# A change to a kernel

A Trainium2 kernel in raw Bass for eight cores. Each change is traced through the code before it is run; then its result is given, and at the end why.

## The inputs

From the reference program:

~~~python
D_MODEL = 1024
BATCH = 8
SEQ = 2048
DEPTH = 4
DEC_BATCH = 8
DEC_SEQ = 64
PAST_LEN = 1024
CHUNK = 64
D_MIX = D_MODEL
D_POOL = D_MIX // 2
D_CONV = D_MIX - D_POOL
POOL_WINDOWS = (2, 4, 8, 16)
N_POOL_GROUPS = len(POOL_WINDOWS)
POOL_GROUP = D_POOL // N_POOL_GROUPS
POOL_STATE = max(POOL_WINDOWS) - 1
N_CONV_HEADS = 8
CONV_HEAD = D_CONV // N_CONV_HEADS
CONV_WIDTH = 3
D_FF = ((8 * D_MODEL // 3 + 127) // 128) * 128
D_IN = D_POOL + 3 * D_CONV
EPS = 1e-6
kernel_name = "hybrid_pool_shortconv_streaming_encoder_step"
def setup_inputs(seed: int = 0) -> dict:
    key = jax.random.key(seed)
    ks = jax.random.split(key, 24)
    f32 = jnp.float32
    def nrm(k, shape, scale):
        return jax.random.normal(k, shape, f32) * scale
    def gain(k, shape):
        return 1.0 + 0.02 * jax.random.normal(k, shape, f32)
    return {
        "x_prompt": nrm(ks[0], (BATCH, SEQ, D_MODEL), 1.0),
        "x_sample": nrm(ks[1], (DEC_BATCH, DEC_SEQ, D_MODEL), 1.0),
        "state_pool": nrm(ks[2], (DEPTH, DEC_BATCH, POOL_STATE, D_POOL), 1.0),
        "state_conv": nrm(ks[3], (DEPTH, DEC_BATCH, CONV_WIDTH - 1, D_CONV), 1.0),
        "state_ffn_conv": nrm(ks[4], (DEPTH, DEC_BATCH, CONV_WIDTH - 1, 2 * D_FF), 1.0),
        "w_in": nrm(ks[5], (DEPTH, D_MODEL, D_IN), D_MODEL ** -0.5),
        "pool_mix": nrm(ks[6], (DEPTH, N_POOL_GROUPS, POOL_GROUP, POOL_GROUP), POOL_GROUP ** -0.5),
        "pool_scale": gain(ks[7], (DEPTH, D_POOL)),
        "conv_w": nrm(ks[8], (DEPTH, CONV_WIDTH, D_CONV), CONV_WIDTH ** -0.5),
        "g_pool_out": gain(ks[9], (DEPTH, D_POOL)),
        "g_conv_out": gain(ks[10], (DEPTH, D_CONV)),
        "w_out": nrm(ks[11], (DEPTH, D_MIX, D_MODEL), D_MIX ** -0.5),
        "g_pre_mix": gain(ks[12], (DEPTH, D_MODEL)),
        "g_post_mix": gain(ks[13], (DEPTH, D_MODEL)),
        "g_pre_ffn": gain(ks[14], (DEPTH, D_MODEL)),
        "g_post_ffn": gain(ks[15], (DEPTH, D_MODEL)),
        "w_up": nrm(ks[16], (DEPTH, D_MODEL, 2 * D_FF), D_MODEL ** -0.5),
        "ffn_conv_w": nrm(ks[17], (DEPTH, CONV_WIDTH, 2 * D_FF), CONV_WIDTH ** -0.5),
        "w_down": nrm(ks[18], (DEPTH, D_FF, D_MODEL), D_FF ** -0.5),
        "g_final": gain(ks[19], (D_MODEL,)),
    }
~~~

## The kernel

This version passes the check below. Parts that the changes do not touch are left out, as marked.

~~~python
import numpy as np
from contextlib import ExitStack
import concourse.bass as bass
import concourse.mybir as mybir
from concourse.bass_utils import run_bass_kernel_spmd
F32 = mybir.dt.float32
BF16 = mybir.dt.bfloat16
ALU = mybir.AluOpType
AF = mybir.ActivationFunctionType
NCORES = 8
L = 4
D = 1024
KT = 8
DFF = 2816
NPAIR = 22
# ... lines 16 to 19 left out
PBANK = 512
ZORDER = (3, 2, 1, 0)
V_PSCALE, V_GPOOL, V_GCONV, V_CW, V_FW = 0, 4, 8, 12, 24
NV_L = 156
NV = L * NV_L
G_PREM, G_POSTM, G_PREF, G_POSTF, G_FIN = 0, 1, 2, 3, 4 * L
# ... lines 26 to 31 left out
    def up(self, key):
        self.n += self.step
        self.at[key] = self.n
        return self.step
# ... lines 36 to 40 left out
    def wait_ge(self, sem, key):
        if self.counting:
            return
        v = sem.at[key]
        if self.seen.get(id(sem), 0) < v:
            self.seen[id(sem)] = v
            self.i.wait_ge(sem.h, v)
# ... lines 48 to 57 left out
    def ap(self, lo, hi, p=128):
        assert 0 <= lo < hi <= self.n, (lo, hi, self.n)
        return self.t[0:p, lo:hi]
# ... lines 61 to 104 left out
NT = 17
HB = 1040
HS = 2080
HW = 2144
NB = 1104
# ... lines 110 to 117 stand in the diff
        return HS, 64
    return (128 * t, 128) if t < 8 else (HB + 128 * (t - 8), 128)
def cat_col(a):
    return a if a < HB else a - HB + 1024
# ... lines 122 to 161 stand in the diff
    return USE_AT[u] % NXS
def writer_of_tile(l, kind, t):
    if kind == "u":
        return (l, "o", t)
    return (l - 1, "d", t) if l else ("i", 0, t)
def unit_no(l, kind, i):
    return l * NU + {"z": 0, "o": 8, "ua": 12, "da": 34, "ub": 45, "db": 67}[kind] + i
def slots_of_units():
    read = []
# ... lines 171 to 177 stand in the diff
    for q in range(NSLOT, L * NU):
        slot.append(slot[read[q - NSLOT]])
    return read, slot
# ... lines 181 to 184 left out
def build_nc():
    nc = bass.Bass("TRN2", target_bir_lowering=False)
    tab = unit_table()
    xp_d = nc.dram_tensor("xp", [SEQ, D], F32, kind="ExternalInput").ap()
    xs_d = nc.dram_tensor("xs", [DSEQ, D], F32, kind="ExternalInput").ap()
# ... lines 190 to 192 left out
    vec_d = nc.dram_tensor("vecs", [128, NV], F32, kind="ExternalInput").ap()
# ... lines 194 to 201 left out
    res_d = nc.dram_tensor("res", [NT, 128, D], F32, kind="Internal").ap()
# ... lines 203 to 205 left out
    with es:
        def sbuf(name, n32):
            return es.enter_context(nc.sbuf_tensor("sb_" + name, [128, n32], F32))
        def sem(name, step=1):
            return Sem(es.enter_context(nc.semaphore(name)), step)
# ... lines 211 to 228 left out
        ps = es.enter_context(nc.psum_tensor("psum_all", [128, 8 * PBANK], F32))
        Z_MM = sem("z_product")
# ... lines 231 to 234 left out
        T_MM = sem("tile_turned_in_psum")
# ... lines 236 to 238 left out
        A_SQ = sem("head_squares")
        A_LN = sem("head_log")
        A_RT = sem("head_roots")
# ... lines 242 to 248 stand in the diff
        D_INIT = sem("constants_set")
        D_VEC = sem("gains_folded")
        D_CU = sem("gated_u")
        D_PO = sem("pooled")
        D_TAP = sem("conv_tap")
        D_MB = sem("conv_gated")
        D_FIN = sem("head_normed")
# ... lines 256 to 261 stand in the diff
        P_ID = sem("identity_set")
        P_HV = sem("pool_history_set")
        P_HC = sem("conv_history_set")
        P_IN = sem("sample_history_set")
        P_LEV = sem("pool_level")
        P_SUM = sem("pool_sum")
        P_KV = sem("pool_rows_kept")
# ... lines 269 to 275 stand in the diff
        X_OUT = [sem("x_out_%d" % k, 16) for k in range(NXS)]
        H_IN = [sem("tile_turned_%d" % k, 16) for k in range(2)]
        G_IN = {k: sem("gain_in_" + k, 16) for k in ("post", "pre")}
        PM_IN = sem("pool_mix_in", 16)
        VEC_IN = sem("vectors_in", 16)
# ... lines 281 to 288 stand in the diff
        hv = [V(b_h, kt * HW // 2, HW, BF16) for kt in range(KT)]
        h3 = b_h[:, :].bitcast(BF16).rearrange("p (k c) -> p k c", k=KT)
        wslot = [V(b_w, s * UNIT // 2, UNIT, BF16) for s in range(NSLOT)]
        gain = {"post": V(b_g, 0, D), "pre": V(b_g, D, D)}
        vec = V(b_vec, 0, NV)
        pmix = V(b_pm, 0, 512, BF16)
        ones128 = V(b_cst, 0, 128, BF16)
        onesblk = V(b_cst, 64, 128, BF16)
# ... lines 297 to 300 left out
        tmp = [V(b_tp, i * D, D) for i in range(2)]
# ... lines 302 to 304 left out
        def take(n, cnt, dt=F32):
            nonlocal o
            w = n if dt == F32 else n // 2
            vs = [V(b_r, o + i * w, n, dt) for i in range(cnt)]
            o += w * cnt
            return vs
        cat_a = take(1024, KT, BF16)
# ... lines 312 to 318 stand in the diff
        sqc = take(368, 2, BF16)
        sqp = take(368, 2, BF16)
        rts = take(736, 2)
# ... lines 322 to 330 left out
        def cat(k, a, n):
            a = cat_col(a)
            return cat_a[k].ap(a, a + n) if a < 1024 else cat_b[k].ap(a - 1024, a - 1024 + n)
# ... lines 334 to 336 left out
        def bank(k, lo, hi, p=128):
            return ps[0:p, k * PBANK + lo:k * PBANK + hi]
        def pair(k, p=128):
            return ps[0:p, k * 2 * PBANK:(k + 1) * 2 * PBANK]
        def ss(u, c, p):
            k = NORM_AT[u] % 8 * 2 + c if c < 2 else 16 + POST_AT[u] % 8 * 2 + c - 2
            return b_ss[0:p, k:k + 1]
        def rows(u):
# ... lines 345 to 360 stand in the diff
                return None
            w = NORMS[i]
# ... lines 363 to 396 left out
        def run_pe(pe):
            held = {}
            def own(k, sem_, key):
                if k in held:
                    pe.wait_ge(*held[k])
                held[k] = (sem_, key)
            def h_ready(l, kind, lo, hi):
                for t in range(NT):
                    a, p = tile_col(t)
                    if a < hi and a + p > lo:
# ... lines 407 to 414 stand in the diff
                for kt in range(KT):
                    m = pe.i.matmul(bank(2 * k + kt // 4, kt % 4 * 128, kt % 4 * 128 + p),
                                    src.ap(kt * 128, kt * 128 + 128, p), ident.ap(0, p, p), start=True, stop=True)
                m.then_inc(T_MM.h, T_MM.up(u))
            def z_product(l, p, m):
                ci, j = PARTS[l][p]
# ... lines 421 to 433 left out
            def pool_mix(l, p):
                ci, j = PARTS[l][p]
                n = ZTILES[ci][1]
                k = 4 + p % 2
                own(k, D_FIN, (l, p, 1))
                pe.wait_ge(PM_IN, l)
                pe.wait_ge(D_PO, (l, p))
                pe.i.matmul(bank(k, 0, n), pmix.ap(j * 128, j * 128 + 128), pooled[p % 2].ap(0, n),
# ... lines 442 to 453 stand in the diff
                a, p = tile_col(t)
                pairs_of[u] = k
                own(2 * k, D_POST, u)
                own(2 * k + 1, D_POST, u)
# ... lines 458 to 464 stand in the diff
                    w = wslot[W_SLOT[q]]
                    for hf in range(2):
# ... lines 467 to 473 left out
            def down_product(u, k, give_back):
                l, _, t = u
                blk, src, base = ("a", act_a, 0) if t < 8 else ("b", act_b, HB)
# ... lines 477 to 511 left out
            def up_product_b(l, i, t_):
# ... lines 513 to 516 left out
                for c, k in enumerate(up_banks[i, t_]):
# ... lines 518 to 520 left out
                    for kt in range(KT):
                        c0 = kt * 256 + t_ * 128
                        m = pe.i.matmul(bank(k, 0, 370), w.ap(c0, c0 + 128), hv[kt].ap(a - 2, a + 368),
                                        start=kt == 0, stop=kt == KT - 1)
                m.then_inc(U_MM.h, U_MM.up((l, "b", i, t_)))
# ... lines 526 to 565 stand in the diff
                for t, k in zip(DB_TILES, DB_PAIRS):
                    down_product((l, "d", t), k, t == DB_TILES[-1])
        ua_pair = {}
        def run_act(act):
            def root(u, which):
                p = rows(u)
                c = 2 if which == "post" else 0
                act.wait_ge(D_INIT, 0)
                act.wait_ge(A_SSQ, (u, which))
                act.i.activation(out=ss(u, c + 1, p), in_=ss(u, c, p), func=AF.Ln,
                                 bias=epsv.ap(0, 1, p)).then_inc(A_TLN.h, A_TLN.up((u, which)))
                act.wait_ge(A_TLN, (u, which))
                act.i.activation(out=ss(u, c + 1, p), in_=ss(u, c + 1, p), func=AF.Exp,
                                 scale=-0.5).then_inc(A_TRT.h, A_TRT.up((u, which)))
            def squares_post(u):
# ... lines 581 to 609 stand in the diff
                act.wait_ge(P_HV, (l, p))
                if p >= 2:
                    act.wait_ge(D_PO, (l, p - 2))
                act.i.activation(out=vb[p % 2].ap(16, 16 + n), in_=bank(0, 0, n),
                                 func=AF.Copy).then_inc(A_Z.h, A_Z.up((l, p, 0)))
                act.wait_ge(Z_MM, (l, p, 1))
                if p >= 2:
# ... lines 617 to 630 stand in the diff
            def newest_tap(l, p):
# ... lines 632 to 650 stand in the diff
                f = up_slot(0, i, t_)
                act.wait_ge(U_MM, (l, "a", i, t_))
                if i >= 2:
                    act.wait_ge(P_GATE, (l, "a", i - 2))
                act.i.activation(out=b_r[:, f:f + 1024], in_=pair(ua_pair[l, i, t_]), func=AF.Copy,
                                 scale=vcol(l, V_FW + 88 + i + NPAIR * t_)).then_inc(A_UT.h, A_UT.up((l, "a", i, t_)))
            def up_taps_b(l, i, t_):
# ... lines 658 to 671 left out
                m.then_inc(A_UT.h, A_UT.up((l, "b", i, t_)))
            def silu(l, blk, i):
                n = NB if blk == "b" else 1024
                f = up_slot(blk == "b", i, 0)
# ... lines 676 to 717 stand in the diff
                    squares_pre((l, "d", t))
                squares_post((l, "d", DA_TILES[-1]))
# ... lines 720 to 730 left out
        def run_dve(dve):
            def pre_norm(u):
                p = rows(u)
                x = xv[slot_of(u)].ap(0, D, p)
                dve.wait_ge(*rooted(u, "pre"))
                g, key = gain_of(u)
                dve.wait_ge(G_IN[g], key)
                if is_final(u):
                    dve.i.scalar_tensor_tensor(x, x, ss(u, 1, p), gain[g].ap(0, D, p), ALU.mult,
                                               ALU.mult).then_inc(D_Y.h, D_Y.up(u))
                else:
                    dve.i.scalar_tensor_tensor(hst[NORM_AT[u] % 2].ap(0, D, p), x, ss(u, 1, p), gain[g].ap(0, D, p),
                                               ALU.mult, ALU.mult).then_inc(D_HST.h, D_HST.up(u))
            def post_norm(u):
                p = rows(u)
                dve.wait_ge(*rooted(u, "post"))
                dve.wait_ge(G_IN["post"], u[:2])
# ... lines 748 to 762 stand in the diff
                                           ALU.add).then_inc(D_TAP.h, D_TAP.up((l, p, 1)))
                dve.wait_ge(D_TAP, (l, p, 1))
                dve.i.scalar_tensor_tensor(c, cu.ap(0, n), vcol(l, V_CW + j), c, ALU.mult,
                                           ALU.add).then_inc(D_TAP.h, D_TAP.up((l, p, 0)))
            def pooling(l, p):
                ci, j = PARTS[l][p]
                n = ZTILES[ci][1]
                dve.wait_ge(P_SUM, (l, p))
                if p >= 2:
                    dve.wait_ge(PM_MM, (l, p - 2))
                dve.i.scalar_tensor_tensor(pooled[p % 2].ap(0, n), Tfin[p % 2].ap(0, n), 1.0 / (2 << j),
                                           vb[p % 2].ap(16, 16 + n), ALU.mult,
# ... lines 775 to 781 stand in the diff
            def head_norm(l, p, pool):
                ci, j = PARTS[l][p]
                a, n = ZTILES[ci]
                dve.wait_ge(A_RT, (l, p))
# ... lines 786 to 792 stand in the diff
                ci, j = PARTS[l][p]
                n = ZTILES[ci][1]
                cu = cub[p % 2]
# ... lines 796 to 838 left out
            for g in range(4):
                w = 2 << g
                dve.i.memset(invc[g].ap(0, 16), 1.0).then_inc(D_INIT.h, D_INIT.up(("inv", g)))
                dve.wait_ge(D_INIT, ("inv", g))
                for t in range(min(w - 1, 16)):
                    dve.i.memset(invc[g].ap(t, t + 1), float(w) / (t + 1))
# ... lines 845 to 890 stand in the diff
                        dve.i.tensor_copy(h3[:, :, HB - 2:HB],
                                          h3[:, :, 1022:1024]).then_inc(D_HALO.h, D_HALO.up(l))
# ... lines 893 to 906 left out
        def run_pool(pool):
            issued = [0]
            def weights(n):
                for _ in range(n):
                    q = issued[0]
                    if q == L * NU:
                        return
                    issued[0] += 1
                    if q >= NSLOT and not pool.counting:
                        pool.wait_ge(*release[READ[q - NSLOT]])
                    k = W_SLOT[q]
                    pool.i.dma_start(out=wslot[k].ap(0, UNIT),
                                     in_=wts_d[unit_source(q)]).then_inc(W_IN[k].h, W_IN[k].up(q))
# ... lines 920 to 923 left out
            def root(u, which):
                p = rows(u)
                c = 2 if which == "post" else 0
                pool.wait_ge(A_SSQ, (u, which))
                pool.i.tensor_tensor(ss(u, c + 1, p), ss(u, c, p), epsv.ap(0, 1, p),
                                     ALU.add).then_inc(P_EPS.h, P_EPS.up((u, which)))
# ... lines 930 to 943 stand in the diff
            def pool_history(l, p):
                ci, j = PARTS[l][p]
# ... lines 946 to 956 left out
            def conv_history(l, p):
                ci, j = PARTS[l][p]
# ... lines 959 to 967 left out
            def keep_pool_rows(l, p):
                ci, j = PARTS[l][p]
# ... lines 970 to 992 left out
            def sums(l, p):
                ci, j = PARTS[l][p]
# ... lines 995 to 1018 left out
            def gate(l, blk, i):
# ... lines 1020 to 1023 left out
                dst = (act_b if blk == "b" else act_a)[i].ap(0, n)
                pool.i.tensor_tensor(dst, b_r[:, g:g + n], b_r[:, v:v + n],
                                     ALU.mult).then_inc(P_GATE.h, P_GATE.up((l, blk, i)))
            pool.wait_ge(D_INIT, "id")
# ... lines 1028 to 1045 stand in the diff
                    sums(l, p)
# ... lines 1047 to 1083 stand in the diff
                    root((l, "d", t), "post")
                    root((l, "d", t), "pre")
                weights(11)
# ... lines 1087 to 1097 left out
        def run_sp(sp):
            def load_gain(slot, row, key):
                sp.i.dma_start(out=gain[slot].ap(0, D), in_=gain_d[row:row + 1, :].broadcast_to([128, D])).then_inc(
                    G_IN[slot].h, G_IN[slot].up(key))
            def load_x(k):
# ... lines 1103 to 1112 left out
                if k < 2 * NT:
                    src = rows_of(u[2], xp_d, xs_d)
                else:
                    src = res_d[u[2], 0:p, :]
                    w = (u[0], "o", u[2]) if u[1] == "d" else (u[0] - 1, "d", u[2])
                    sp.wait_ge(X_OUT[slot_of(w)], w)
                sp.i.dma_start(out=xv[x].ap(0, D, p), in_=src).then_inc(X_IN[x].h, X_IN[x].up(u))
            def store_x(u):
                p, x = rows(u), slot_of(u)
                if is_final(u):
# ... lines 1123 to 1129 stand in the diff
                if u[0] == "i" and USE_AT[u] >= 2:
                    load_x(USE_AT[u] + NXS - 2)
                if u[0] != "i":
                    store_x(u)
                if not is_final(u) and not by_pe(u):
                    sp.wait_ge(D_HST, u)
                    a, p = tile_col(u[2])
                    k = NORM_AT[u] % 2
                    sp.i.dma_start_transpose(out=h3[:, :, a:a + p], in_=hst[k].ap(0, D, p)).then_inc(
                        H_IN[k].h, H_IN[k].up(u))
                if u[0] != "i":
                    load_x(USE_AT[u] + NXS - 2)
            load_x(0)
# ... lines 1143 to 1164 stand in the diff
                    sp.wait_ge(D_POST, (l - 1, "d", DB_TILES[-1]))
                    load_gain("post", 4 * l + G_POSTM, (l, "o"))
                sp.wait_ge(D_HST, last)
# ... lines 1168 to 1252 left out
~~~

## The check

Each version is built for the chip and then run in the instruction-level simulator with its race detector on. The run must end, and the outputs must be finite and agree with the reference within bounds. A version can fail by a data race, a semaphore race, a deadlock, NaN or inf, wrong values, a read of memory that it has not written, or a refusal by the build. The simulator fills memory that was never written with NaN and refuses most reads of bytes that still belong to an earlier tile.

## Change 1, to the kernel above

~~~diff
--- before.py
+++ after.py
@@ -110,8 +110,8 @@
 GAP = 1024
 ZTILES = ((0, 352), (352, 336), (688, 336), (HB, 368), (HB + 368, 368), (HB + 736, 368))
 NPART = 24
-BURST = 12
-TURNED = 6
+FIRST = 6
+TURNED = 8
 NU = 78
 def tile_col(t):
     if t == 16:
@@ -122,40 +122,49 @@
 def parts_of(l):
     if l:
         return [(ci, j) for ci in range(6) for j in ZORDER]
-    first = [(0, 3), (1, 3), (0, 2), (1, 2), (2, 3), (2, 2), (0, 1), (1, 1), (2, 1), (3, 3), (3, 2), (3, 1),
-             (0, 0), (1, 0), (2, 0), (3, 0)]
-    return first + [(ci, j) for ci in (4, 5) for j in ZORDER]
+    return [(ci, j) for j in ZORDER for ci in (0, 1)] + [(ci, j) for ci in range(2, 6) for j in ZORDER]
 PARTS = [parts_of(l) for l in range(L)]
 PART_AT = [{cj: p for p, cj in enumerate(PARTS[l])} for l in range(L)]
-INIT_IN = {0: (3, 4, 5), 2: (6,), 3: (7,), 5: (8,), 6: (9,), 7: (10,), 9: (11,), 10: (12,), 11: (13,), 13: (14,),
-           14: (15,), 15: (16,)}
-def z_late(l, p):
+MIX_STEPS = [(12, 13, 14, 15, 16, 17, 18, 19, 20, 21, 22, 23)] + [(7, 8, 11, 12, 13, 15, 16, 17, 19, 20, 22, 23)] * 3
+NMIX = 12
+UP_STEPS = {1: 12, 2: 13, 3: 14, 4: 15, 5: 16}
+O_FREED = 6
+UP_POSTS = {0: (11,), 2: (12,), 3: (13,), 4: (14,), 5: (15,), 6: (16,)}
+UP_SQUARES = {0: (10,), 1: (11,), 2: (12,), 3: (13,), 4: (14,), 5: (15,), 6: (16,)}
+UP_NORMS = {0: (9, 10), 1: (11,), 2: (12,), 3: (13,), 4: (14,), 5: (15,), 6: (16,)}
+def out_tile(l, p):
+    return [(l, "o", t) for t, s in enumerate(MIX_STEPS[l]) if s == p]
+def out_squares(l, p):
+    return [(l, "o", t) for t in range(NMIX - 2) if MIX_STEPS[l][t + 2] == p]
+def out_norms(l, p):
+    return [(l, "o", t) for t in range(NMIX - 3) if MIX_STEPS[l][t + 3] == p]
+def up_tiles(table, l, i):
+    return [(l, "o", t) for t in table.get(i, ())]
+INIT_STEPS = {2: 6, 3: 7, 4: 8, 5: 9, 6: 10, 7: 11, 8: 12, 9: 13, 10: 14, 11: 15, 12: 16}
+def late_squares(l, p):
     if l == 0:
-        return [("i", 0, t) for t in INIT_IN.get(p, ())]
+        return [("i", 0, INIT_STEPS[p])] if p in INIT_STEPS else []
     return [(l - 1, "d", 15)] if p == 1 else []
-def ua_post(l, i):
-    return [(l, "o", BURST + i)] if BURST + i < NT else []
-def ua_late(l, i):
-    return [(l, "o", BURST + i - 1)] if BURST + i <= NT else []
+def late_norms(l, p):
+    return late_squares(l, p - 1) if p else []
 DA_TILES = tuple(range(8))
 DB_TILES = (16,) + tuple(range(8, 16))
-DB_PAIRS = (1, 2, 3, 0, 1, 2, 0, 1, 3)
+DB_PAIRS = (1, 2, 3, 1, 2, 0, 1, 2, 3)
+UP_PAIRS = (1, 3, 0, 2)
 def norm_order():
-    us = [("i", 0, t) for t in range(3)]
+    us = [("i", 0, t) for t in range(FIRST)]
     for l in range(L):
         for p in range(NPART):
-            us += z_late(l, p)
-        us += [(l, "o", t) for t in range(BURST - 1)]
-        for i in range(NPAIR):
-            us += ua_late(l, i)
+            us += late_squares(l, p)
+        us += [(l, "o", t) for t in range(NT)]
         us += [(l, "d", t) for t in DA_TILES + DB_TILES[:-1]]
     return us + [(L - 1, "d", DB_TILES[-1])]
 NORMS = norm_order()
 NORM_AT = {u: i for i, u in enumerate(NORMS)}
 POSTS = [(l, k, t) for l in range(L) for k in "od" for t in (range(NT) if k == "o" else DA_TILES + DB_TILES)]
 POST_AT = {u: i for i, u in enumerate(POSTS)}
-USES = [("i", 0, t) for t in range(NT)] + POSTS
-USE_AT = {u: i for i, u in enumerate(USES)}
+USES = NORMS
+USE_AT = NORM_AT
 def is_final(u):
     return u[:2] == (L - 1, "d")
 def slot_of(u):
@@ -171,7 +180,7 @@
     for l in range(L):
         z = [unit_no(l, "z", i) for i in range(8)]
         ua = [unit_no(l, "ua", i) for i in range(NPAIR)]
-        read += z + ua[:NT - BURST] + [unit_no(l, "o", i) for i in range(4)] + ua[NT - BURST:]
+        read += z + ua[:O_FREED] + [unit_no(l, "o", i) for i in range(4)] + ua[O_FREED:]
         read += [unit_no(l, "da", i) for i in range(NPAIR // 2)]
         read += [unit_no(l, "ub", i) for i in range(NPAIR)] + [unit_no(l, "db", i) for i in range(NPAIR // 2)]
     slot = list(range(NSLOT))
@@ -242,7 +251,6 @@
         A_SSQ = sem("token_squares")
         A_TLN = sem("token_log")
         A_TRT = sem("token_root")
-        A_HT = sem("turned_tile_copied")
         A_UT = sem("up_newest_tap")
         A_SILU = sem("silu_done")
         A_ST = sem("state_in_psum")
@@ -256,6 +264,7 @@
         D_POST = sem("post_normed")
         D_ADD = sem("residual_added_v")
         D_HST = sem("pre_normed")
+        D_HT = sem("turned_tile_copied")
         D_Y = sem("final_normed")
         D_HALO = sem("halo_copied")
         D_UTAP = sem("up_tap")
@@ -269,7 +278,6 @@
         P_KC = sem("conv_rows_kept")
         P_EPS = sem("token_mean_eps")
         P_RT = sem("token_root_g")
-        P_ADD = sem("residual_added_g")
         P_GATE = sem("gated")
         W_IN = [sem("weights_in_%d" % k, 16) for k in range(NSLOT)]
         X_IN = [sem("x_in_%d" % k, 16) for k in range(NXS)]
@@ -281,8 +289,8 @@
         S_IN = [sem("state_in_%d" % k, 16) for k in range(3)]
         S_OUT = [sem("state_out_%d" % k, 16) for k in range(5)]
         sems = [Z_MM, PM_MM, ST_MM, O_MM, U_MM, T_MM, D_UNIT, A_Z, A_TAP, A_SQ, A_LN, A_RT, A_SSQ, A_TLN, A_TRT,
-                A_HT, A_UT, A_SILU, D_INIT, D_VEC, D_CU, D_PO, D_TAP, D_MB, D_FIN, D_POST, D_ADD, D_HST, D_Y, D_HALO,
-                A_ST, D_UTAP, P_ID, P_HV, P_HC, P_IN, P_LEV, P_SUM, P_KV, P_KC, P_EPS, P_RT, P_ADD, P_GATE, PM_IN,
+                D_HT, A_UT, A_SILU, D_INIT, D_VEC, D_CU, D_PO, D_TAP, D_MB, D_FIN, D_POST, D_ADD, D_HST, D_Y, D_HALO,
+                A_ST, D_UTAP, P_ID, P_HV, P_HC, P_IN, P_LEV, P_SUM, P_KV, P_KC, P_EPS, P_RT, P_GATE, PM_IN,
                 VEC_IN]
         sems += W_IN + X_IN + X_OUT + H_IN + S_IN + S_OUT + list(G_IN.values())
         xv = [V(b_x, i * D, D) for i in range(NXS)]
@@ -312,7 +320,7 @@
         vb = take(384, 2)
         cub = take(370, 2)
         gcs = take(368, 2)
-        ca = take(368, 2)
+        ca = take(368, 3)
         Tk = take(384, 3)
         Tfin = take(368, 2)
         pooled = take(368, 2, BF16)
@@ -345,16 +353,14 @@
             return 64 if u[2] == 16 else 128
         release = {}
         pairs_of = {}
-        def added(u):
-            return (P_ADD, u) if u[1] == "o" and u[2] % 2 else (D_ADD, u)
         def rooted(u, which):
-            if u[0] == "i" or (u[1] == "o" and u[2] < BURST and which == "post"):
+            if u[0] == "i" and u[2] < FIRST:
                 return A_TRT, (u, which)
             return P_RT, (u, which)
         def by_pe(u):
             return u[0] == "i" and u[2] < TURNED
         def turned(u):
-            return (A_HT, u) if by_pe(u) else (H_IN[NORM_AT[u] % 2], u)
+            return (D_HT, u) if by_pe(u) else (H_IN[NORM_AT[u] % 2], u)
         def hst_free(u):
             i = NORM_AT[u] - 2
             if i < 0:
@@ -407,8 +413,8 @@
                         pe.wait_ge(*turned(writer_of_tile(l, kind, t)))
             def turn(u, k):
                 p = rows(u)
-                own(2 * k, A_HT, u)
-                own(2 * k + 1, A_HT, u)
+                own(2 * k, D_HT, u)
+                own(2 * k + 1, D_HT, u)
                 pe.wait_ge(P_ID, 0)
                 pe.wait_ge(D_HST, u)
                 src = hst[NORM_AT[u] % 2]
@@ -442,12 +448,12 @@
                             start=True, stop=True).then_inc(PM_MM.h, PM_MM.up((l, p)))
             def mean_squares(l, p):
                 n = ZTILES[PARTS[l][p][0]][1]
-                own(6, A_LN, (l, p))
-                own(7, A_LN, (l, p))
+                own(0, A_LN, (l, p))
+                own(1, A_LN, (l, p))
                 pe.wait_ge(A_SQ, (l, p, 0))
-                pe.i.matmul(bank(6, 0, n), onesblk.ap(0, 128), sqc[p % 2].ap(0, n), start=True, stop=True)
+                pe.i.matmul(bank(0, 0, n), onesblk.ap(0, 128), sqc[p % 2].ap(0, n), start=True, stop=True)
                 pe.wait_ge(A_SQ, (l, p, 1))
-                pe.i.matmul(bank(7, 0, n), ones128.ap(0, 128), sqp[p % 2].ap(0, n),
+                pe.i.matmul(bank(1, 0, n), ones128.ap(0, 128), sqp[p % 2].ap(0, n),
                             start=True, stop=True).then_inc(ST_MM.h, ST_MM.up((l, p)))
             def out_product(u, k):
                 l, _, t = u
@@ -458,7 +464,7 @@
                 for ci, (za, zn) in enumerate(ZTILES):
                     if za < a + p and za + zn > a:
                         for j in range(4):
-                            pe.wait_ge(D_FIN, (l, PART_AT[l][ci, j], 1))
+                            pe.wait_ge(D_FIN, (l, PART_AT[l][ci, j], 0))
                 for kt in range(KT):
                     q = unit_no(l, "o", kt // 2)
                     pe.wait_ge(W_IN[W_SLOT[q]], q)
@@ -526,40 +532,42 @@
                 if t_:
                     release[q] = (U_MM, (l, "b", i, 1))
             for t in range(3):
-                turn(("i", 0, t), t)
+                turn(("i", 0, t), t + 1)
             for l in range(L):
                 for p in range(NPART):
-                    for m in range(4):
-                        z_product(l, p, m)
-                        if p and m == 2:
-                            pool_mix(l, p - 1)
+                    z_product(l, p, 0)
+                    z_product(l, p, 1)
+                    z_product(l, p, 2)
+                    if p >= 2:
+                        mean_squares(l, p - 2)
                     if p:
-                        mean_squares(l, p - 1)
+                        pool_mix(l, p - 1)
+                    z_product(l, p, 3)
                     if l == 0 and p == 0:
                         turn(("i", 0, 3), 2)
                         turn(("i", 0, 4), 3)
-                        turn(("i", 0, 5), 0)
-                out_product((l, "o", 0), 0)
+                        turn(("i", 0, 5), 2)
+                    for u in late_norms(l, p):
+                        if by_pe(u):
+                            turn(u, 3)
+                    for u in out_tile(l, p):
+                        out_product(u, 3)
+                mean_squares(l, NPART - 2)
                 pool_mix(l, NPART - 1)
-                out_product((l, "o", 1), 1)
-                mean_squares(l, NPART - 1)
-                out_product((l, "o", 2), 0)
-                out_product((l, "o", 3), 1)
-                k = 2
-                for t in range(4, BURST):
-                    out_product((l, "o", t), k)
-                    k = (k + 1) % 4
+                turn_of = 0
                 for i in range(NPAIR):
                     for t_ in range(2):
-                        ua_pair[l, i, t_] = k
+                        ua_pair[l, i, t_] = UP_PAIRS[turn_of % 4]
                         up_product_a(l, i, t_)
-                        k = (k + 1) % 4
-                    for u in ua_post(l, i):
-                        out_product(u, k)
-                        k = (k + 1) % 4
+                        turn_of += 1
+                        if i == 0 and t_ == 0:
+                            mean_squares(l, NPART - 1)
+                    for u in up_tiles({k: (t,) for k, t in UP_STEPS.items()}, l, i):
+                        out_product(u, UP_PAIRS[turn_of % 4])
+                        turn_of += 1
                 for t in DA_TILES:
-                    down_product((l, "d", t), k, t == DA_TILES[-1])
-                    k = (k + 1) % 4
+                    down_product((l, "d", t), UP_PAIRS[turn_of % 4], t == DA_TILES[-1])
+                    turn_of += 1
                 for i in range(NPAIR):
                     up_product_b(l, i, 0)
                     up_product_b(l, i, 1)
@@ -581,29 +589,22 @@
                 p = rows(u)
                 act.wait_ge(O_MM, u)
                 if POST_AT[u] >= 2:
-                    act.wait_ge(*added(POSTS[POST_AT[u] - 2]))
+                    act.wait_ge(D_ADD, POSTS[POST_AT[u] - 2])
                 act.i.activation(out=tmpj[POST_AT[u] % 2].ap(0, D, p), in_=pair(pairs_of[u], p), func=AF.Square,
                                  scale=1.0 / 32, accum_out=ss(u, 2, p)).then_inc(A_SSQ.h, A_SSQ.up((u, "post")))
-                if rooted(u, "post")[0] is A_TRT:
-                    root(u, "post")
             def squares_pre(u):
                 p = rows(u)
                 x = slot_of(u)
                 if u[0] == "i":
                     act.wait_ge(X_IN[x], u)
                 else:
-                    act.wait_ge(*added(u))
+                    act.wait_ge(D_ADD, u)
                 if hst_free(u) is not None:
                     act.wait_ge(*hst_free(u))
                 act.i.activation(out=hst[NORM_AT[u] % 2].ap(0, D, p), in_=xv[x].ap(0, D, p), func=AF.Square,
                                  scale=1.0 / 32, accum_out=ss(u, 0, p)).then_inc(A_SSQ.h, A_SSQ.up((u, "pre")))
                 if rooted(u, "pre")[0] is A_TRT:
                     root(u, "pre")
-            def turned_copy(u, k):
-                a, p = tile_col(u[2])
-                act.wait_ge(T_MM, u)
-                src = pair(k).rearrange("p (k c) -> p k c", k=KT)[:, :, 0:p]
-                act.i.activation(out=h3[:, :, a:a + p], in_=src, func=AF.Copy).then_inc(A_HT.h, A_HT.up(u))
             def z_copies(l, p):
                 n = ZTILES[PARTS[l][p][0]][1]
                 act.wait_ge(Z_MM, (l, p, 0))
@@ -617,14 +618,16 @@
                     act.wait_ge(D_CU, (l, p - 2))
                 act.i.activation(out=gcs[p % 2].ap(0, n), in_=bank(1, 0, n),
                                  func=AF.Copy).then_inc(A_Z.h, A_Z.up((l, p, 1)))
-            def head_squares(l, p):
-                ci, j = PARTS[l][p]
-                n = ZTILES[ci][1]
+            def conv_squares(l, p):
+                n = ZTILES[PARTS[l][p][0]][1]
                 if p >= 2:
                     act.wait_ge(ST_MM, (l, p - 2))
                 act.wait_ge(D_MB, (l, p))
-                act.i.activation(out=sqc[p % 2].ap(0, n), in_=ca[p % 2].ap(0, n),
+                act.i.activation(out=sqc[p % 2].ap(0, n), in_=ca[p % 3].ap(0, n),
                                  func=AF.Square).then_inc(A_SQ.h, A_SQ.up((l, p, 0)))
+            def pool_squares(l, p):
+                ci, j = PARTS[l][p]
+                n = ZTILES[ci][1]
                 act.wait_ge(PM_MM, (l, p))
                 act.i.activation(out=sqp[p % 2].ap(0, n), in_=bank(4 + p % 2, 0, n), func=AF.Square,
                                  scale=vcol(l, V_PSCALE + j)).then_inc(A_SQ.h, A_SQ.up((l, p, 1)))
@@ -632,19 +635,20 @@
                 ci, j = PARTS[l][p]
                 n = ZTILES[ci][1]
                 act.wait_ge(D_CU, (l, p))
-                if p >= 2:
-                    act.wait_ge(D_FIN, (l, p - 2, 0))
-                act.i.activation(out=ca[p % 2].ap(0, n), in_=cub[p % 2].ap(2, 2 + n), func=AF.Copy,
+                if p >= 3:
+                    act.wait_ge(D_FIN, (l, p - 3, 0))
+                act.i.activation(out=ca[p % 3].ap(0, n), in_=cub[p % 2].ap(2, 2 + n), func=AF.Copy,
                                  scale=vcol(l, V_CW + 8 + j)).then_inc(A_TAP.h, A_TAP.up((l, p)))
-            def head_roots(l, p):
+            def head_logs(l, p):
                 n = ZTILES[PARTS[l][p][0]][1]
                 act.wait_ge(ST_MM, (l, p))
                 if p >= 2:
-                    act.wait_ge(D_FIN, (l, p - 2, 1))
-                src = ps[:, 6 * PBANK:8 * PBANK].rearrange("p (b c) -> p b c", c=PBANK)[:, :, 0:n]
-                r = rts[p % 2].ap(0, 2 * n)
-                act.i.activation(out=r.rearrange("p (b c) -> p b c", c=n), in_=src, func=AF.Ln,
+                    act.wait_ge(D_FIN, (l, p - 2, 0))
+                src = ps[:, 0:2 * PBANK].rearrange("p (b c) -> p b c", c=PBANK)[:, :, 0:n]
+                act.i.activation(out=rts[p % 2].ap(0, 2 * n).rearrange("p (b c) -> p b c", c=n), in_=src, func=AF.Ln,
                                  bias=epsv.ap(0, 1)).then_inc(A_LN.h, A_LN.up((l, p)))
+            def head_roots(l, p):
+                r = rts[p % 2].ap(0, 2 * ZTILES[PARTS[l][p][0]][1])
                 act.wait_ge(A_LN, (l, p))
                 act.i.activation(out=r, in_=r, func=AF.Exp, scale=-0.5).then_inc(A_RT.h, A_RT.up((l, p)))
             def up_taps_a(l, i, t_):
@@ -676,42 +680,43 @@
                 act.wait_ge(D_UTAP, (l, blk, i, 0, 1))
                 g = b_r[:, f:f + n]
                 act.i.activation(out=g, in_=g, func=AF.Silu).then_inc(A_SILU.h, A_SILU.up((l, blk, i)))
-            for t in range(3):
+            for t in range(FIRST):
                 squares_pre(("i", 0, t))
-                if t:
-                    turned_copy(("i", 0, t - 1), t - 1)
-            turned_copy(("i", 0, 2), 2)
             act.wait_ge(VEC_IN, 0)
             act.wait_ge(D_INIT, 0)
             for l in range(L):
+                act.wait_ge(VEC_IN, min(l, 1))
                 for p in range(NPART):
+                    if p:
+                        for u in out_tile(l, p - 1):
+                            squares_post(u)
                     z_copies(l, p)
+                    if p >= 2:
+                        head_logs(l, p - 2)
+                    newest_tap(l, p)
+                    if p >= 2:
+                        head_roots(l, p - 2)
                     if p:
-                        head_squares(l, p - 1)
-                    newest_tap(l, p)
-                    for u in z_late(l, p):
+                        conv_squares(l, p - 1)
+                        pool_squares(l, p - 1)
+                    for u in late_squares(l, p) + out_squares(l, p):
                         squares_pre(u)
-                    if l == 0 and p == 0:
-                        turned_copy(("i", 0, 3), 2)
-                        turned_copy(("i", 0, 4), 3)
-                        turned_copy(("i", 0, 5), 0)
-                    if p:
-                        head_roots(l, p - 1)
-                squares_post((l, "o", 0))
-                head_squares(l, NPART - 1)
-                squares_post((l, "o", 1))
-                head_roots(l, NPART - 1)
-                squares_pre((l, "o", 0))
-                for t in range(2, BURST):
-                    squares_post((l, "o", t))
-                    squares_pre((l, "o", t - 1))
+                for u in out_tile(l, NPART - 1):
+                    squares_post(u)
+                head_logs(l, NPART - 2)
+                head_roots(l, NPART - 2)
+                conv_squares(l, NPART - 1)
+                pool_squares(l, NPART - 1)
                 for i in range(NPAIR):
                     up_taps_a(l, i, 0)
+                    if i == 0:
+                        head_logs(l, NPART - 1)
+                        head_roots(l, NPART - 1)
                     up_taps_a(l, i, 1)
                     silu(l, "a", i)
-                    for u in ua_post(l, i):
-                        squares_post(u)
-                    for u in ua_late(l, i):
+                    if i in UP_STEPS:
+                        squares_post((l, "o", UP_STEPS[i]))
+                    for u in up_tiles(UP_SQUARES, l, i):
                         squares_pre(u)
                 for t in DA_TILES[:-1]:
                     squares_post((l, "d", t))
@@ -748,15 +753,19 @@
                 tv = tmp[POST_AT[u] % 2].ap(0, D, p)
                 dve.i.scalar_tensor_tensor(tv, pair(pairs_of[u], p), ss(u, 3, p), gain["post"].ap(0, D, p),
                                            ALU.mult, ALU.mult).then_inc(D_POST.h, D_POST.up(u))
-                if added(u)[0] is D_ADD:
-                    x = xv[slot_of(u)].ap(0, D, p)
-                    dve.wait_ge(X_IN[slot_of(u)], u)
-                    dve.wait_ge(D_POST, u)
-                    dve.i.tensor_tensor(x, x, tv, ALU.add).then_inc(D_ADD.h, D_ADD.up(u))
+                x = xv[slot_of(u)].ap(0, D, p)
+                dve.wait_ge(X_IN[slot_of(u)], u)
+                dve.wait_ge(D_POST, u)
+                dve.i.tensor_tensor(x, x, tv, ALU.add).then_inc(D_ADD.h, D_ADD.up(u))
+            def turned_copy(u, k):
+                a, p = tile_col(u[2])
+                dve.wait_ge(T_MM, u)
+                src = pair(k).rearrange("p (k c) -> p k c", k=KT)[:, :, 0:p]
+                dve.i.tensor_copy(h3[:, :, a:a + p], src).then_inc(D_HT.h, D_HT.up(u))
             def older_taps(l, p):
                 ci, j = PARTS[l][p]
                 n = ZTILES[ci][1]
-                c, cu = ca[p % 2].ap(0, n), cub[p % 2]
+                c, cu = ca[p % 3].ap(0, n), cub[p % 2]
                 dve.wait_ge(A_TAP, (l, p))
                 dve.wait_ge(P_HC, (l, p))
                 dve.i.scalar_tensor_tensor(c, cu.ap(1, 1 + n), vcol(l, V_CW + 4 + j), c, ALU.mult,
@@ -775,7 +784,7 @@
                                            ALU.subtract).then_inc(D_PO.h, D_PO.up((l, p)))
             def conv_gate(l, p):
                 n = ZTILES[PARTS[l][p][0]][1]
-                c = ca[p % 2].ap(0, n)
+                c = ca[p % 3].ap(0, n)
                 dve.wait_ge(Z_MM, (l, p, 3))
                 dve.wait_ge(D_TAP, (l, p, 0))
                 dve.i.tensor_tensor(c, bank(3, 0, n), c, ALU.mult).then_inc(D_MB.h, D_MB.up((l, p)))
@@ -786,7 +795,7 @@
                 if pool:
                     dst, src, g = cat(j, a, n), bank(4 + p % 2, 0, n), V_GPOOL
                 else:
-                    dst, src, g = cat(4 + j, a, n), ca[p % 2].ap(0, n), V_GCONV
+                    dst, src, g = cat(4 + j, a, n), ca[p % 3].ap(0, n), V_GCONV
                 dve.i.scalar_tensor_tensor(dst, src, vcol(l, g + j), rts[p % 2].ap(pool * n, pool * n + n),
                                            ALU.mult, ALU.mult).then_inc(D_FIN.h, D_FIN.up((l, p, pool)))
             def gated_u(l, p):
@@ -845,46 +854,62 @@
             dve.i.memset(h3[:, :, HB + GAP:HS], 0.0)
             dve.i.memset(halfv.ap(0, 1), -0.5)
             dve.i.memset(epsv.ap(0, 1), EPS).then_inc(D_INIT.h, D_INIT.up(0))
-            for t in range(3):
-                pre_norm(("i", 0, t))
+            pre_norm(("i", 0, 0))
+            pre_norm(("i", 0, 1))
+            turned_copy(("i", 0, 0), 1)
+            pre_norm(("i", 0, 2))
+            turned_copy(("i", 0, 1), 2)
+            turned_copy(("i", 0, 2), 3)
+            pre_norm(("i", 0, 3))
+            pre_norm(("i", 0, 4))
+            turned_copy(("i", 0, 3), 2)
+            pre_norm(("i", 0, 5))
+            turned_copy(("i", 0, 4), 3)
+            turned_copy(("i", 0, 5), 2)
             v3 = b_vec[:, :].rearrange("p (l c) -> p l c", l=L)
-            sg = v3[:, :, V_GPOOL:V_GPOOL + 4]
-            dve.wait_ge(VEC_IN, 0)
-            dve.i.tensor_tensor(sg, sg, v3[:, :, V_PSCALE:V_PSCALE + 4], ALU.mult).then_inc(D_VEC.h, D_VEC.up(0))
-            dve.wait_ge(D_VEC, 0)
+            for k, (lo, hi) in enumerate(((0, 1), (1, L))):
+                sg = v3[:, lo:hi, V_GPOOL:V_GPOOL + 4]
+                dve.wait_ge(VEC_IN, k)
+                dve.i.tensor_tensor(sg, sg, v3[:, lo:hi, V_PSCALE:V_PSCALE + 4],
+                                    ALU.mult).then_inc(D_VEC.h, D_VEC.up(k))
+            dve.wait_ge(D_VEC, 1)
             for l in range(L):
                 for p in range(NPART):
                     if p:
                         older_taps(l, p - 1)
+                    if p >= 3:
+                        head_norm(l, p - 3, 1)
+                    if p:
                         pooling(l, p - 1)
                         conv_gate(l, p - 1)
-                    if p >= 2:
-                        head_norm(l, p - 2, 0)
                     gated_u(l, p)
-                    if p >= 2:
-                        head_norm(l, p - 2, 1)
-                    for u in z_late(l, p):
+                    if p:
+                        for u in out_tile(l, p - 1):
+                            post_norm(u)
+                    if p >= 3:
+                        head_norm(l, p - 3, 0)
+                    for u in late_norms(l, p):
+                        pre_norm(u)
+                        if by_pe(u):
+                            turned_copy(u, 3)
+                    for u in out_norms(l, p):
                         pre_norm(u)
                 older_taps(l, NPART - 1)
+                head_norm(l, NPART - 3, 1)
                 pooling(l, NPART - 1)
                 conv_gate(l, NPART - 1)
+                head_norm(l, NPART - 3, 0)
+                head_norm(l, NPART - 2, 1)
                 head_norm(l, NPART - 2, 0)
-                head_norm(l, NPART - 2, 1)
-                post_norm((l, "o", 0))
-                post_norm((l, "o", 1))
-                head_norm(l, NPART - 1, 0)
-                head_norm(l, NPART - 1, 1)
-                pre_norm((l, "o", 0))
-                for t in range(2, BURST):
-                    post_norm((l, "o", t))
-                    pre_norm((l, "o", t - 1))
                 for i in range(NPAIR):
+                    for u in up_tiles(UP_POSTS, l, i):
+                        post_norm(u)
                     up_older_taps_a(l, i, 0)
-                    if i:
-                        for u in ua_post(l, i - 1):
-                            post_norm(u)
+                    if i == 0:
+                        head_norm(l, NPART - 1, 1)
+                        head_norm(l, NPART - 1, 0)
                     up_older_taps_a(l, i, 1)
-                    for u in ua_late(l, i):
+                    for u in up_tiles(UP_NORMS, l, i):
                         pre_norm(u)
                     if i == 2:
                         dve.wait_ge(*turned((l, "o", 7)))
@@ -930,14 +955,6 @@
                 pool.wait_ge(P_EPS, (u, which))
                 pool.i.tensor_tensor(ss(u, c + 1, p), ss(u, c + 1, p), halfv.ap(0, 1, p),
                                      ALU.pow).then_inc(P_RT.h, P_RT.up((u, which)))
-            def add(u):
-                if added(u)[0] is P_ADD:
-                    p = rows(u)
-                    x = xv[slot_of(u)].ap(0, D, p)
-                    pool.wait_ge(X_IN[slot_of(u)], u)
-                    pool.wait_ge(D_POST, u)
-                    pool.i.tensor_tensor(x, x, tmp[POST_AT[u] % 2].ap(0, D, p),
-                                         ALU.add).then_inc(P_ADD.h, P_ADD.up(u))
             def before(l, p):
                 ci, j = PARTS[l][p]
                 return PART_AT[l][ci - 1, j]
@@ -1028,18 +1045,27 @@
             ida = ident.ap(0, 128)
             pool.i.affine_select(ida, ida, [[1, 128]], ALU.is_equal, 0.0, base=0,
                                  channel_multiplier=-1).then_inc(P_ID.h, P_ID.up(0))
-            pool.wait_ge(X_IN[1], ("i", 0, 1))
+            pool.wait_ge(X_IN[0], ("i", 0, 0))
             weights(2)
             pool_history(0, 0)
             conv_history(0, 0)
-            pool.wait_ge(X_IN[4], ("i", 0, 4))
+            pool.wait_ge(X_IN[3], ("i", 0, 3))
             pool_mix_in(0)
             weights(2)
+            pool.wait_ge(X_IN[5], ("i", 0, 5))
+            weights(4)
             for l in range(L):
                 if l:
                     pool_history(l, 0)
                     conv_history(l, 0)
                 for p in range(NPART):
+                    for u in late_norms(l, p):
+                        root(u, "pre")
+                    if p:
+                        for u in out_squares(l, p - 1):
+                            root(u, "pre")
+                        for u in out_tile(l, p - 1):
+                            root(u, "post")
                     keep_pool_rows(l, p)
                     if p + 1 < NPART:
                         pool_history(l, p + 1)
@@ -1047,37 +1073,28 @@
                     keep_conv_rows(l, p)
                     if p + 1 < NPART:
                         conv_history(l, p + 1)
-                    if l == 0 and p == 0:
-                        pool.wait_ge(X_IN[7], ("i", 0, 7))
-                        weights(2)
-                    if l == 0 and p == 3:
-                        weights(6)
-                    if l:
-                        for u in z_late(l, p):
-                            root(u, "pre")
+                    if l == 0 and p == 2:
+                        weights(4)
                     if p > 20:
                         weights(2)
+                for u in out_squares(l, NPART - 1):
+                    root(u, "pre")
+                for u in out_tile(l, NPART - 1):
+                    root(u, "post")
                 weights(2)
-                root((l, "o", 0), "pre")
-                add((l, "o", 1))
-                for t in range(2, BURST):
-                    root((l, "o", t - 1), "pre")
-                    add((l, "o", t))
                 if l + 1 < L:
                     pool_mix_in(l + 1)
-                pool.wait_ge(D_FIN, (l, NPART - 1, 1))
                 for i in range(NPAIR):
                     if i == 15:
                         pool.wait_ge(O_MM, (l, "o", NT - 1))
-                    if i == NT - BURST:
+                    if i == O_FREED:
                         weights(4)
-                    if i:
-                        for u in ua_late(l, i):
-                            add(u)
-                    for u in ua_post(l, i):
-                        root(u, "post")
-                    for u in ua_late(l, i):
+                    if i in UP_STEPS:
+                        root((l, "o", UP_STEPS[i]), "post")
+                    for u in up_tiles(UP_SQUARES, l, i):
                         root(u, "pre")
+                    if i == 0:
+                        pool.wait_ge(D_FIN, (l, NPART - 1, 0))
                     gate(l, "a", i)
                     weights(1)
                 for t in DA_TILES[:-1]:
@@ -1123,7 +1140,7 @@
                     sp.wait_ge(D_Y, u)
                     dst = rows_of(u[2], yp_d, ys_d)
                 else:
-                    sp.wait_ge(*added(u))
+                    sp.wait_ge(D_ADD, u)
                     dst = res_d[u[2], 0:p, :]
                 sp.i.dma_start(out=dst, in_=xv[x].ap(0, D, p)).then_inc(X_OUT[x].h, X_OUT[x].up(u))
             def normed(u):
@@ -1143,22 +1160,22 @@
             load_gain("pre", G_PREM, "i")
             load_x(1)
             load_x(2)
-            sp.wait_ge(W_IN[0], 0)
+            sp.i.dma_start(out=vec.ap(0, NV_L), in_=vec_d[:, 0:NV_L]).then_inc(VEC_IN.h, VEC_IN.up(0))
             load_x(3)
             load_x(4)
             load_x(5)
-            sp.i.dma_start(out=vec.ap(0, NV), in_=vec_d).then_inc(VEC_IN.h, VEC_IN.up(0))
-            sp.wait_ge(W_IN[2], 2)
+            sp.i.dma_start(out=vec.ap(NV_L, NV), in_=vec_d[:, NV_L:NV]).then_inc(VEC_IN.h, VEC_IN.up(1))
+            sp.wait_ge(W_IN[3], 3)
             load_x(6)
             load_x(7)
+            for t in range(FIRST):
+                normed(("i", 0, t))
+            load_gain("post", G_POSTM, (0, "o"))
             for k, (b, d) in enumerate(((b_stp, stp_d), (b_stc, stc_d), (b_uo, stf_d))):
                 sp.i.dma_start(out=b[:, :], in_=d).then_inc(S_IN[k].h, S_IN[k].up(0))
-            load_gain("post", G_POSTM, (0, "o"))
-            for t in range(3):
-                normed(("i", 0, t))
             for l in range(L):
                 for p in range(NPART):
-                    for u in z_late(l, p):
+                    for u in late_squares(l, p):
                         normed(u)
                         last = u
                 if l:
~~~

### Trace

1. Hunks in order.
   - Constants: `FIRST = 6`, `TURNED = 8`.
   - Part order, `MIX_STEPS`, `UP_*` tables, `UP_PAIRS`, `DB_PAIRS`, `NORMS`, and `USES = NORMS`.
   - Weight read order by `O_FREED = 6`.
   - Semaphores: `A_HT` becomes `D_HT`; `P_ADD` goes.
   - `ca` gets three buffers (368 more words per partition in `b_r`).
   - PE: `mean_squares` moves from banks 6, 7 to 0, 1 and lags two parts; `out_product` runs inside the part loop on pair 3.
   - ACT: squares, logs and roots are split and delayed; `turned_copy` leaves.
   - DVE: `turned_copy` arrives, all adds are here, `head_norm` lags three parts with pool first, the gains are folded in two pieces.
   - Pool: roots move, `add` goes, early `weights` counts change.
   - SP: the vector load is split into two DMAs on `VEC_IN`; the order of loads changes.

2. Slots of x. `norm_order` gives i 0..5, then i 6..16 from `INIT_STEPS`, then o 0..16, d 0..7, 16, 8..14, and d 15 in the next layer's part 1. That is i followed by `POSTS`, so `USES = NORMS` gives the same sequence as the old `USES`. Nothing changes for slots.

3. Start. PE turns i 0, 1, 2 on pairs 1, 2, 3, then does part 0, then turns 3, 4, 5 on pairs 2, 3, 2. ACT's `squares_pre` of i 5 reuses the stage of i 3, so it needs that turn, which stands after `z_product(0, 0, 3)`. Does part 0 need ACT to have passed i 5? It needs tiles 0..2, which DVE copies before `pre_norm(("i", 0, 3))`, and banks 2, 3 released by D_HT of tile 0. No cycle. DVE reading PSUM and writing bf16 into SBUF is legal for `tensor_copy`.

4. Banks 0, 1. In step p PE writes z products 0, 1, 2, then `mean_squares(l, p - 2)`, whose `own(0, A_LN, ...)` waits for the previous holder. ACT at p does `z_copies(l, p)`, then `head_logs(l, p - 2)`, so the copies precede the statistics. At p = 5, `mean_squares` of 3 needs A_SQ of 3 from ACT's trip 4, which needs PM_MM of 3 from PE's step 4. This closes. The exact holder set by `z_product` is left out.

5. Head norm. DVE at p does `head_norm(l, p - 3, 1)` with A_RT of p - 3 from ACT's trip p - 1. `newest_tap(l, p)` waits D_FIN of (p - 3, 0), done in DVE's trip p after `gated_u(l, p)`, which needs only earlier ACT work. With `ca[p % 3]` that wait is the right one. `rts[p % 2]` is refilled after D_FIN (p - 2, 0), the second of the two norms. Sound.

6. Out products. D_FIN (q, 0) comes in DVE's trip q + 3, so a product at the end of step s needs q ≤ s - 3. Layer 0: tile 0 needs q = 6, s = 12; tile 5 needs 11, s = 17; tile 10 spans column blocks 3 and 4, needs 19, s = 22; tile 11 needs 19, s = 23. Layer 1: tile 0 needs 3, s = 7; tile 2 needs 7, s = 11; tile 10 needs 19, s = 22. All hold. The post norm at p waits a Pool root at the top of Pool's trip p, fed by ACT's `squares_post` at the top of its trip p. No circle.

7. h overwritten while z still reads? Tile 0's norm in layer 1 comes at step 12, and its columns were last read at part 3. Its out product waited D_FIN of all four heads of that block, which follows their z products, so the transposed store follows the reads.

8. Weights. Issued: 2 + 2 + 4, then 4 at p == 2, two each at p = 21, 22, 23 and two after: 20 units. That is the old count of 12 early units (2 + 2 + 2 + 6) plus the same eight. Pool's i = 0..5 issue six more; at i == 6 the four o units are awaited, whose last tile 16 is produced at PE's i = 5 (`UP_STEPS`). `read` puts o after `ua[:6]`. Consistent.

9. Scratch at the layer's turn. ACT now does `up_taps_a(l, 0, 0)` before `head_logs(l, 23)`, so an up slot in `b_r` is written while `rts` and `ca` of part 23 live. Do they overlap? `up_slot`, the starting `o` and the size of `b_r` are left out, so neither the overlap nor the 368-word growth can be settled. Pool's gate keeps `pool.wait_ge(D_FIN, (l, NPART - 1, 0))`, now the last head norm.

10. The vector load. Old: one DMA, `VEC_IN.up(0)`, value 16. New, on SP: `vec.ap(0, NV_L)` with `VEC_IN.up(0)` (16), then `load_x(3)`, `load_x(4)`, `load_x(5)`, then `vec.ap(NV_L, NV)` with `VEC_IN.up(1)` (32). Waits: ACT's `act.wait_ge(VEC_IN, 0)` for 16 and DVE's `dve.wait_ge(VEC_IN, k)` for 16 and then 32.

11. Does anything hold the second DMA until the first has landed or been seen? Between them stand only `load_x(3..5)`. Units 3..5 are first uses of their slots (the prefix of `load_x` is left out, but x slots carry no use of `VEC_IN`, and no printed SP line waits on `VEC_IN`). The next SP wait, `sp.wait_ge(W_IN[3], 3)`, comes after both. So both DMAs may be in flight on one semaphore.

12. Does the shared SP queue save it? The Trainium skill's DMA page says each of up to 16 engines posts its own +1, completion is not FIFO per issuing engine, and two DMAs in flight on one semaphore let early increments of the second fill a wait meant for the first; it asks for one semaphore per in-flight slot. So, taking only the two DMAs and the wait, value 16 could be, say, 12 from the first and 4 from the second: such a wait could be met by different increments. The rest keeps apart what flies together: `W_IN` and `X_IN` per slot, `H_IN` per stage, `S_IN` three for three loads, `G_IN` per slot with the next post load behind D_POST.

13. Consequence. DVE's first fold of layer 0 rests on the wait for 16. The wait for 32 on DVE is sound, since it needs all of both, but it comes after the fold that read with 16.

14. Remaining SP order. S_IN loads now follow `normed` of i 0..5, which need only turns 0..5 and slots of earlier tiles. `last` is i 16 in layer 0, so the pre gain is replaced after step 13 and o 0 is normed at step 15. Fine.

15. Weighing. The scheduling, banks, tiles and weights close on printed lines; the scratch layout is open. The one definite fault is `VEC_IN`: two unordered DMAs increment it while engines wait for the intermediate value 16, on every schedule as far as the ordering goes, and near the start of the run. The forecast is a refusal by the race detector as a semaphore race, before any wrong value could matter.

Verdict before the run: it fails with a semaphore race (chance of passing: 13 in 100).

### Result

The version passed the check. It also gave the right result on a Trainium2 chip.

## Why change 1 passed

A near version deadlocked:

~~~text
DeadlockException: Deadlock detected!
simulate(): machine quiescent with 5 timeline(s) still parked — deadlock:
  Core 0: PE waits for DVE, DVE waits for PE.
  Core 0: PE is stuck at I-18540 (EventSemaphore, just before kernel.py:474): head_normed (Sem124) is 87 and must be >= 88. DVE I-6681 (TensorScalarPtr, kernel.py:799) would add 1, but comes 11 instructions after I-6670, where DVE is stuck; 104 more instructions would add to it.
[cut]
~~~

From that version to this one:

~~~diff
--- before.py
+++ after.py
@@ -126,5 +126,5 @@
 PARTS = [parts_of(l) for l in range(L)]
 PART_AT = [{cj: p for p, cj in enumerate(PARTS[l])} for l in range(L)]
-MIX_STEPS = [(12, 13, 14, 15, 16, 17, 18, 19, 20, 21, 22, 23)] + [(7, 8, 11, 12, 13, 15, 16, 17, 19, 20, 21, 23)] * 3
+MIX_STEPS = [(12, 13, 14, 15, 16, 17, 18, 19, 20, 21, 22, 23)] + [(7, 8, 11, 12, 13, 15, 16, 17, 19, 20, 22, 23)] * 3
 NMIX = 12
 UP_STEPS = {1: 12, 2: 13, 3: 14, 4: 15, 5: 16}
~~~

The place nearest to breaking is an out product placed inside the part loop. `out_product` waits `pe.wait_ge(D_FIN, (l, PART_AT[l][ci, j], 0))` for every block its tile overlaps. DVE gives D_FIN of (q, 0) only in its trip q + 3, after `gated_u(l, p)`, which needs that trip's z products. So the product must stand at PE step q + 3 or later; this rule follows from the code.

In layer 1, tile 10 covers columns 1296 to 1424. It crosses the block edge at 1408, so it needs part 19, and the bound is 22. This version's entry is 22, with no slack.

The near version had 21. Layer 0 adds 48 to D_FIN, and 2 × 20 more makes 88: exactly (1, 19, 0), the awaited value. The count of 87 shows `head_norm(l, p - 3, 1)` of trip 22 done. PE, held at step 21, never reaches the z products of part 22. DVE is stuck 11 instructions before the missing norm, likely in `gated_u(1, 22)`. `post_norm` of the waiting tile 10 would also precede that norm. With 22, PE issues part 22's z products first, and DVE can reach `head_norm(l, p - 3, 0)`.

The trace in hindsight. Step 15 went wrong, and the verdict with it. It took the sharing that steps 11 to 13 describe, the loads of `VEC_IN.up(0)` and `VEC_IN.up(1)` in flight on one semaphore, as a definite fault that the detector would refuse. Step 10's list of waits leaves out `act.wait_ge(VEC_IN, min(l, 1))`, which makes ACT wait for 32 from layer 1 on. The Trainium skill's DMA page supports the hazard: two DMAs in flight on one semaphore can together fill a wait for 16. It does not say that this check's detector reports it for two DMAs issued from SP; that was assumed. The run accepted it; the printed results do not say why, and one correct chip run does not refute the page.

"On every schedule" was too strong. The printed waits for 16 come late: ACT first runs `for t in range(FIRST): squares_pre(("i", 0, t))`, and DVE first copies six turned tiles. An early pass was assumed there, not shown. The passing version still has this sharing.

Step 6 had the right bound and the right numbers, but did not mark tile 10, which stands at its bound of 22 in every layer, as the entry without slack. Step 9 stayed open on omitted layout lines.

To carry over. When products are moved into a software-pipelined loop, compute for each tile the last part it overlaps plus the lag of the stage whose signal it awaits, and compare it with the step table entry by entry, tiles across a block edge first. Keep a DMA hazard from the skill page apart from a claim that the detector will report it.
